# A change to a kernel

A Trainium2 kernel in raw Bass. Each change is traced through the code before it is run; then its result is given, and at the end why.

## The inputs

From the reference program:

~~~python
D_MODEL = 1024
BATCH = 1
SEQ = 2048
DEPTH = 1
DEC_BATCH = 8
DEC_SEQ = 8
PAST_LEN = 4096
PAGE_SIZE = 128
RET_HEADS = 4
RET_DK = 128
RET_DV = 128
RET_WIDTH = RET_HEADS * RET_DV
RET_CHUNK = 128
MLA_HEADS = 8
MLA_NOPE = 64
MLA_ROPE = 32
MLA_V = 64
MLA_WIDTH = MLA_HEADS * MLA_V
Q_LORA = 384
KV_LORA = 256
Q_BLOCK = 128
ROPE_BASE = 10000.0
EPS = 1e-6
N_IN = 2 * RET_HEADS * RET_DK + 2 * RET_WIDTH + Q_LORA + KV_LORA + MLA_ROPE + MLA_WIDTH + 2 * D_MODEL
kernel_name = 'retention_mla_gated_hybrid_step'
_drawn_inputs = setup_inputs
def setup_inputs(seed: int = 0) -> dict:
    key = jax.random.key(seed)
    ks = jax.random.split(key, 20)
    f32 = jnp.float32
    n_pages = PAST_LEN // PAGE_SIZE
    n_pool = (5 * DEC_BATCH * n_pages) // 4
    def nrm(k, shape, scale):
        return jax.random.normal(k, shape, f32) * scale
    x_prompt = nrm(ks[0], (BATCH, SEQ, D_MODEL), 1.0)
    x_sample = nrm(ks[1], (DEC_BATCH, DEC_SEQ, D_MODEL), 1.0)
    cache_kv_latent = nrm(ks[2], (DEPTH, n_pool, PAGE_SIZE, KV_LORA), 1.0)
    cache_k_rope = nrm(ks[3], (DEPTH, n_pool, PAGE_SIZE, MLA_ROPE), 1.0)
    state_retention = nrm(ks[4], (DEPTH, DEC_BATCH, RET_HEADS, RET_DK, RET_DV), 0.5)
    page_table = jax.random.permutation(ks[5], n_pool)[:DEC_BATCH * n_pages].reshape(DEC_BATCH, n_pages).astype(jnp.int32)
    norm_gain = 1.0 + nrm(ks[6], (DEPTH, D_MODEL), 0.02)
    w_in = nrm(ks[7], (DEPTH, D_MODEL, N_IN), D_MODEL ** -0.5)
    q_norm_gain = 1.0 + nrm(ks[8], (DEPTH, Q_LORA), 0.02)
    kv_norm_gain = 1.0 + nrm(ks[9], (DEPTH, KV_LORA), 0.02)
    w_uq = nrm(ks[10], (DEPTH, Q_LORA, MLA_HEADS * (MLA_NOPE + MLA_ROPE)), Q_LORA ** -0.5)
    w_uk = nrm(ks[11], (DEPTH, KV_LORA, MLA_HEADS, MLA_NOPE), KV_LORA ** -0.5)
    w_uv = nrm(ks[12], (DEPTH, KV_LORA, MLA_HEADS, MLA_V), KV_LORA ** -0.5)
    w_branch_ret = nrm(ks[13], (DEPTH, RET_WIDTH, D_MODEL), RET_WIDTH ** -0.5)
    w_branch_mla = nrm(ks[14], (DEPTH, MLA_WIDTH, D_MODEL), MLA_WIDTH ** -0.5)
    w_out = nrm(ks[15], (DEPTH, D_MODEL, D_MODEL), D_MODEL ** -0.5)
    final_norm_gain = 1.0 + nrm(ks[16], (D_MODEL,), 0.02)
    return {'x_prompt': x_prompt, 'x_sample': x_sample,
            'cache_kv_latent': cache_kv_latent, 'cache_k_rope': cache_k_rope,
            'state_retention': state_retention, 'page_table': page_table,
            'norm_gain': norm_gain, 'w_in': w_in, 'q_norm_gain': q_norm_gain,
            'kv_norm_gain': kv_norm_gain, 'w_uq': w_uq, 'w_uk': w_uk, 'w_uv': w_uv,
            'w_branch_ret': w_branch_ret, 'w_branch_mla': w_branch_mla, 'w_out': w_out,
            'final_norm_gain': final_norm_gain}
def setup_inputs(seed=0):
    import zlib
    import numpy as np
    out = dict(_drawn_inputs(seed))
    spreads = {}
    factors = {'cache_kv_latent': 7.208,
     'cache_k_rope': 8.0,
     'q_norm_gain': 8.0,
     'kv_norm_gain': 2.719,
     'final_norm_gain': 2.86}
    for name, (base, spread) in spreads.items():
        noise = np.random.default_rng([zlib.crc32(name.encode()), seed]).standard_normal(out[name].shape)
        drawn = base * np.exp(spread * noise) if base else spread * noise
        out[name] = __import__('jax').numpy.asarray(drawn.astype(out[name].dtype))
    for name, factor in factors.items():
        out[name] = (out[name] * factor).astype(out[name].dtype)
    return out
~~~

## The kernel

This version passes the check below. Parts that the changes do not touch are left out, as marked.

~~~python
import math
from contextlib import ExitStack
import numpy as np
import concourse.bass as bass
from concourse import mybir
F32 = mybir.dt.float32
F32R = mybir.dt.float32r
I32 = mybir.dt.int32
ALU = mybir.AluOpType
ACT = mybir.ActivationFunctionType
AX = mybir.AxisListType
ds = bass.ds
P = 128
D_MODEL, SEQ, DEC_B, DEC_T, PAST = 1024, 2048, 8, 8, 4096
PAGE = 128
RH, RD = 4, 128
NH, NOPE, ROPE, VD = 8, 64, 32, 64
QL, KL = 384, 256
QD = NOPE + ROPE
# ... lines 20 to 22 left out
NKT = D_MODEL // P
TILES = SEQ // P
# ... lines 25 to 28 left out
N_PAGES = PAST // PAGE
NEG = -1e30
def kit(nc, ctx):
# ... lines 32 to 38 left out
    def sb(name, shape, dt=F32):
        return ctx.enter_context(nc.sbuf_tensor(name, shape, dt))
    def ps(name, shape):
        return ctx.enter_context(nc.psum_tensor(name, shape, F32))
    def sem(name):
        taken.append(nc.alloc_semaphore(name))
        return taken[-1]
# ... lines 46 to 60 left out
    cp, sp = angles(ROPE)
# ... lines 62 to 84 left out
def front(nc, T):
    SEC = 4
    ST = SEQ // SEC
    PER = ST // P
# ... lines 89 to 92 left out
    NC = len(CTILES)
    QK_END, V_END, G_END = 2 * RH, NC - 24, NC - 20
    SLOTS = 2 * NC
    QC, KC = QL // P, KL // P
    CV, CQ, CK = 2 * RH, 3 * RH, 3 * RH + QC
    PE_TILE = 2 * RH + QC + KC
# ... lines 99 to 119 left out
    with ExitStack() as ctx:
        sb, ps, sem = kit(nc, ctx)
        def pair(name, shape):
            return sb(name + "_hi", shape, F32R), sb(name + "_lo", shape, F32R)
        ident, gain, ones = sb("a_ident", [P, P]), sb("a_gain", [P, NKT]), sb("a_ones", [P, 2])
# ... lines 125 to 168 left out
        st = sb("m_s", [P, RH, RD])
# ... lines 170 to 183 left out
        (first, consts, memset, halves, squared, squared_v, mean, rs, scaled, turned, h_his, h_los, w_his, w_los, z_mm, sig, z_v, z_a,
         p_in, p_hi, p_lo, pe_up) = (sem("a_" + x) for x in (
             "first consts memset halves squared squared_v mean rs scaled turned h_his h_los w_his w_los z_mm sig z_v z_a "
             "p_in p_hi p_lo pe_up").split())
        x_in, d_in = [sem(f"a_x_in{t}") for t in range(PER)], sem("a_d_in")
        w_in, z_st = [sem(f"a_w_in{u}") for u in range(2)], [sem(f"a_z_st{j}") for j in range(3)]
# ... lines 190 to 192 left out
        S = {x: sem("m_" + x) for x in names}
        zin_qk, zin_c, zin_g = (sem("m_zin_" + x) for x in "qk c g".split())
        st_ro, st_c, st_q, st_k, st_p, st_v, st_s, st_r = (sem("m_st_" + x) for x in "ro c q k p v s r".split())
        tabled, gathered = sem("d_tabled"), sem("d_gathered")
        lq_in, lq_nil, lq_hi, lq_lo, lq_q, lq_made, lq_oh, lq_ol, lq_st = (sem("l_" + x) for x in "in nil hi lo q made oh ol st".split())
        s_in, s_out = ([sem(f"d_{x}{u}") for u in range(2)] for x in ("s_in", "s_out"))
        s_high, s_low, s_cross, s_up, s_new, s_own, s_whole, vm_h, vm_l, sums, spread = (sem("d_" + x) for x in (
# ... lines 200 to 214 left out
        def stored(eng, i):
            if i >= 0:
                eng.wait_ge(z_st[i % 3], 16 * sum(2 if k < NC else 1 for k in range(i % 3, i + 1, 3)))
# ... lines 218 to 241 left out
        LAST = SLOTS * SEC + 2
# ... lines 243 to 254 left out
        def _(sp):
            def load_x(s):
                for t in range(PER):
                    if s:
                        sp.wait_ge(turned, NKT * s + 1)
                    sp.dma_start(xt[:, t], T["x_prompt"][(PER * s + t) * P:(PER * s + t + 1) * P, :]).then_inc(x_in[t], 16)
# ... lines 261 to 274 left out
            def gather(i):
# ... lines 276 to 279 left out
                rows = slice(k * PAGE, (k + 1) * PAGE)
                sp.dma_start(T["LAT"][b, rows], T["lat_pool"][ds(page, 1)].rearrange("a p c -> (a p) c")).then_inc(gathered, 16)
                sp.dma_start(T["PEK"][b, rows], T["pe_pool"][ds(page, 1)].rearrange("a p c -> (a p) c")).then_inc(gathered, 16)
# ... lines 283 to 288 left out
            def store_state(j):
                h, u = divmod(j, 2)
                sp.wait_ge(s_new, j + 1)
                sp.dma_start(T["st_s"][4 * u:4 * u + 4, h].rearrange("b d v -> d b v"), state[u]).then_inc(s_out[u], 16)
            def tile(e, k):
# ... lines 294 to 325 left out
                elif k == 5:
# ... lines 327 to 329 left out
                    if not sample:
                        done(sp, "ctl", e)
                        for x, src in ((1, pe_lo), (0, pe_hi)):
                            sp.dma_start(T["PE"][x, :, c], src[:].bitcast(F32)).then_inc(st_p, 16)
                elif k == 7:
                    done(sp, "qtl", e)
                    for x, src in enumerate((qd_hi[0:NOPE], qd_lo[0:NOPE]) if sample else (qt_hi[0:QD], qt_lo[0:QD])):
                        dst = T["QS"][x] if sample else T["QT"][:, x, :, c].rearrange("h d t -> d h t")
                        sp.dma_start(dst, src.bitcast(F32)).then_inc(st_q, 16)
                    if sample:
                        for x, src in enumerate((qd_hi, qd_lo)):
                            sp.dma_start(T["QR"][:, x], src[NOPE:QD].rearrange("r h t -> r (h t)").bitcast(F32)).then_inc(st_r, 16)
                elif k == 9 and not sample:
                    if prompt(e) % 2:
                        done(sp, "knl", e)
                        both = slice(c.start - P, c.stop)
                        for x, halves in enumerate((kn_hi, kn_lo)):
                            for y, src in enumerate(halves):
                                for o in range(2):
                                    dst = T["KT"].rearrange("(y a e) x d t -> y e x d a t", y=2, e=2)[y, o, x, :, :, both]
                                    sp.dma_start(dst, src[64 * o:64 * o + 64].bitcast(F32)).then_inc(st_k, 16)
                    done(sp, "vvl", e)
                    sp.dma_start(T["VS"][c], vs[:].bitcast(F32)).then_inc(st_v, 16)
                elif k == (30 if sample else 10):
                    done(sp, "rol", e)
                    for x, src in enumerate((ro_hi, ro_lo)):
                        sp.dma_start(T["ROT"][x, :, c].rearrange("(h p) t -> p h t", p=P), src[:, :, 0:w].bitcast(F32)).then_inc(st_ro, 16)
# ... lines 357 to 364 left out
            sp.dma_start(ident[:], T["ident"]).then_inc(first, 16)
# ... lines 366 to 371 left out
            for dst, src in ((decay[:], T["decay"][:, :, 0:P]), (keep[:], T["keep"]), (q_gain[:], T["q_norm_gain"]),
                             (kv_gain[:], T["kv_norm_gain"].to_broadcast([P, KL])), (gam[:], T["gam"]),
                             (decay_s[:], T["decay"][:, :, P:P + NS]), (keep_s[:], T["keep_dec"]), (row_of[:], T["row_of"])):
                sp.dma_start(dst, src).then_inc(consts, 16)
            for g in range(LAST):
# ... lines 377 to 386 left out
                    else:
                        sp.wait_ge(p_lo, k)
                    sp.dma_start(piece_raw(k), PIECES[k][2]).then_inc(p_in, 16)
                each_tile(g, tile)
                if 0 <= g - 8 < DEC_B * N_PAGES:
                    gather(g - 8)
                if g == LQ + 6:
                    done(sp, "rota", LQ_TILE - 1)
                    sp.dma_start(ukt_raw, T["w_ukt"]).then_inc(lq_in, 16)
                elif g == LQ + 14:
                    sp.wait_ge(lq_nil, 2)
                    sp.wait_ge(st_q, 32 * LQ_TILE)
                    for x in range(2):
# ... lines 400 to 412 stand in the diff
            sp.wait_ge(st_p, 32 * TILES)
            sp.wait_ge(st_q, 32 * (TILES + 1))
            sp.wait_ge(st_k, 64 * TILES)
            sp.wait_ge(st_v, 16 * TILES)
            sp.wait_ge(st_ro, 32 * (TILES + 1))
            for u in range(2):
                sp.wait_ge(s_out[u], 16 * RH)
            sp.wait_ge(st_s, 16)
            sp.wait_ge(st_r, 32)
            sp.wait_ge(lq_st, 16 * KC)
        def bc(ap, *shape):
            return ap.to_broadcast(list(shape))
        def over_heads(ap, heads):
# ... lines 426 to 431 left out
        def _(g_):
# ... lines 433 to 435 left out
            g_.memset(st[:], 0.0).then_inc(memset, 1)
            for x in (st_hi, st_lo):
                g_.memset(x[:].bitcast(F32), 0.0).then_inc(memset, 1)
            def power(s):
                g_.wait_ge(halves, 1)
                g_.wait_ge(mean, s + 1)
                if s == 0:
                    g_.tensor_tensor(rstd_x[0:NS, PER:PER + 1], ms[0:NS, PER:PER + 1], half[0:NS, 0:1], ALU.pow)
                else:
                    g_.wait_ge(scaled, PER * s + 1)
                g_.tensor_tensor(rstd_x[:, 0:PER], ms[:, 0:PER], half[:, 0:PER], ALU.pow).then_inc(rs, 1)
            def tile(e, k):
# ... lines 448 to 452 left out
                elif k == -4:
                    done(g_, "rota", e)
                    if e == 0:
                        g_.wait_ge(consts, 128)
                    g_.tensor_tensor(zqk, zqk, decay_s[:] if sample else decay[:], ALU.mult).then_inc(S["rotd"], 1)
                elif k == -2:
# ... lines 459 to 462 left out
                    g_.tensor_tensor(qk_lo[:, :, 0:w], zqk, qk_hi[:, :, 0:w].bitcast(F32), ALU.subtract).then_inc(S["qkl"], 1)
                elif k == -1:
                    done(g_, "cgh", e)
                    g_.tensor_tensor(cg_lo[:, :, 0:w], zcq, cg_hi[:, :, 0:w].bitcast(F32), ALU.subtract).then_inc(S["cgl"], 1)
# ... lines 467 to 474 left out
                elif k == (2 if sample else 3):
                    done(g_, "ah", e)
                    g_.tensor_tensor(a_lo[0:w, :, 0:w], am[0:w, :, 0:w], a_hi[0:w, :, 0:w].bitcast(F32), ALU.subtract).then_inc(S["al"], 1)
# ... lines 478 to 481 left out
                elif k == 7 and not sample:
                    done(g_, "sh", e)
                    g_.tensor_tensor(st_lo[:], st[:], st_hi[:].bitcast(F32), ALU.subtract).then_inc(S["sl"], 1)
                elif k == (29 if sample else 8):
                    done(g_, "roh", e)
                    g_.tensor_tensor(ro_lo[:, :, 0:w], zg[:, :, 0:w], ro_hi[:, :, 0:w].bitcast(F32), ALU.subtract).then_inc(S["rol"], 1)
# ... lines 488 to 490 left out
            def masked_values(j):
# ... lines 492 to 496 left out
                rows = bc(row_of[:, 4 * u:4 * u + 4].rearrange("p (a b) -> p a b", b=1), NS, 4, RD)
                for out, src, by in ((vm_hi, v_hi, vm_h), (vm_lo, v_lo, vm_l)):
                    g_.tensor_tensor(out, bc(src[0:NS, h:h + 1].bitcast(F32), NS, 4, RD), rows, ALU.mult).then_inc(by, 1)
# ... lines 500 to 510 left out
        def _(a):
            def square(s, n, t, x, rows, arrived):
                a.wait_ge(arrived, 16 * (s + 1))
                a.wait_ge(squared, 3 * min(s, 1) + 4 * max(s - 1, 0) + n)
                a.activation(junk_x[0:rows], x, ACT.Square, accum_out=ss[0:rows, t:t + 1]).then_inc(squared, 1)
# ... lines 516 to 558 left out
            def copy(out, src, name):
                a.activation(out, src, ACT.Copy).then_inc(S[name], 1)
# ... lines 561 to 564 left out
            def tile(e, k):
# ... lines 566 to 622 left out
                if k == 3 and not sample:
# ... lines 624 to 626 left out
                    if n:
                        a.wait_ge(st_p, 32 * n)
                    a.activation(pe_hi[:], bk[0:ROPE, B1, KL:KL + P], ACT.Copy)
                    copy(ct_hi[:, :, n % 2], bk[:, B1, 0:KL].rearrange("p (c t) -> p c t", c=KC), "cth")
                elif k == 5:
# ... lines 632 to 639 left out
                    for x in range(2):
                        out = qd_hi[0:NOPE] if sample else qt_hi[0:QD]
                        rows = slice(0, NOPE if sample else QD)
# ... lines 643 to 700 left out
            for g in range(LAST):
# ... lines 702 to 709 left out
                if k is not None:
                    a.wait_ge(p_in, 16 * (k + 1))
                    if k == 0:
                        a.wait_ge(consts, 128)
# ... lines 714 to 722 left out
                for c in range(KC):
                    if g == LQ + 22 + 2 * c:
                        a.wait_ge(lq_made, KC)
                        a.wait_ge(st_q, 32 * LQ_TILE)
                        a.activation(ql[c][:, :, 0:NS].rearrange("p b (h t) -> p h b t", h=NH),
                                     bk[:, B0 + c].rearrange("p (h b t) -> p h b t", h=NH, b=DEC_B), ACT.Copy).then_inc(lq_oh, 1)
# ... lines 729 to 732 left out
        def _(v):
# ... lines 734 to 756 left out
            def low_w(i):
                m = CTILES[i % NC][1]
                v.wait_ge(w_his, i + 1)
                low = w_hi[:, i % 2, :, m:2 * m] if i % NC == PE_TILE else w_lo[:, i % 2, :, 0:m]
# ... lines 761 to 780 left out
            def low(out, src, hi, name):
# ... lines 782 to 786 left out
            def tile(e, k):
# ... lines 788 to 862 left out
                    v.tensor_tensor(st[:], st[:], bc(gam[:].rearrange("p (a b) -> p a b", b=1), P, RH, RD), ALU.mult).then_inc(S["s2"], 1)
                elif k == 5:
                    done(v, "qth", e)
                    out, hi = (qd_lo[0:NOPE], qd_hi[0:NOPE]) if sample else (qt_lo[0:QD], qt_hi[0:QD])
                    rows = slice(0, NOPE if sample else QD)
# ... lines 868 to 895 left out
                if sample:
                    if k >= 6 and k % 2 == 0 and (k - 6) // 2 < UNITS:
                        j = (k - 6) // 2
                        v.wait_ge(s_high, j + 1)
                        v.tensor_tensor(ss_lo, state[j % 2], ss_hi.bitcast(F32), ALU.subtract).then_inc(s_low, 1)
# ... lines 901 to 936 left out
            for k in range(NKT):
                v.wait_ge(h_his, 2 * NKT)
                v.scalar_tensor_tensor(h_lo[:, k, ST:ST + NS], bk[:, 3, k * NS:(k + 1) * NS], gain[:, k:k + 1],
                                       h_hi[:, k, ST:ST + NS].bitcast(F32), ALU.mult, ALU.subtract).then_inc(h_los, 1)
            for g in range(LAST):
# ... lines 942 to 949 left out
                if k is not None:
                    v.wait_ge(p_hi, k + 1)
                    if k == 0:
                        v.wait_ge(consts, 128)
                    v.scalar_tensor_tensor(PIECES[k][1], piece_raw(k), q_gain[:, k:k + 1] if k < QC else 1.0, PIECES[k][0].bitcast(F32),
                                           ALU.mult, ALU.subtract).then_inc(p_lo, 1)
# ... lines 956 to 962 left out
                if g == LQ + 15:
                    v.wait_ge(lq_hi, 1)
                    v.tensor_tensor(ukt_lo, ukt_raw, ukt_hi.bitcast(F32), ALU.subtract).then_inc(lq_lo, 1)
                for c in range(KC):
                    if g == LQ + 23 + 2 * c:
                        v.wait_ge(lq_oh, c + 1)
                        v.tensor_tensor(ql[c][:, :, NS:2 * NS].rearrange("p b (h t) -> p h b t", h=NH),
                                        bk[:, B0 + c].rearrange("p (h b t) -> p h b t", h=NH, b=DEC_B),
                                        ql[c][:, :, 0:NS].rearrange("p b (h t) -> p h b t", h=NH).bitcast(F32),
                                        ALU.subtract).then_inc(lq_ol, 1)
# ... lines 973 to 976 left out
        def _(p):
            def turn(s, k):
# ... lines 979 to 984 left out
                else:
                    p.wait_ge(scaled, PER)
# ... lines 987 to 1031 left out
            def tile(e, k):
# ... lines 1033 to 1086 left out
                elif k == 3 and not sample:
# ... lines 1088 to 1090 left out
                    p.transpose(bk[0:ROPE, B1, KL:KL + P], ke[:], ident[:]).then_inc(S["ct"], 1)
                elif k == 4 and not sample:
# ... lines 1093 to 1096 left out
                    i.then_inc(S["st"], 1)
# ... lines 1098 to 1169 left out
            p.wait_ge(scaled, PER + 1)
# ... lines 1171 to 1174 left out
            for g in range(LAST):
                project(g)
                each_tile(g, tile)
                if g == LQ + 20:
# ... lines 1179 to 1182 left out
                    for c in range(KC):
                        for x in range(NH // 2):
                            w = slice(c * P, (c + 1) * P)
# ... lines 1186 to 1188 left out
def attend_paged(nc, T, ident, head, uv, ol):
    G, NG = 4, N_PAGES // 4
    W = G * PAGE
    NU = NG // 2 + 1
    with ExitStack() as ctx:
        sb, ps, sem = kit(nc, ctx)
        ones = sb("p_ones", [NS, P])
        hide = sb("p_hide", [NS, DEC_T])
        lat, pe = sb("p_lat", [P, 2, N_PAGES, KL]), sb("p_pe", [P, 2, N_PAGES, ROPE])
        lat_n, pe_n = sb("p_lat_n", [DEC_T, 2, KL]), sb("p_pe_n", [DEC_T, 2, ROPE])
        flip = sb("p_flip", [P, 2])
        qb = [sb(f"p_qb{u}", [P, 4, P], F32R) for u in range(2)]
        twice = [sb(f"p_twice{u}", [P, 2 * P]) for u in range(2)]
        lt = [[sb(f"p_lt{x}{u}", [P, 2, W], F32R) for x in range(2)] for u in range(2)]
        rt = [sb(f"p_rt{u}", [P, 2 * PAGE], F32R) for u in range(2)]
        low_q = sb("p_low_q", [NS, 2, W])
        sc = sb("p_sc", [P, 2, PAST // 2 + DEC_T])
        mx, nm = sb("p_mx", [P, 2, NU + 1]), sb("p_nm", [P, 2])
        prob = sb("p_prob", [P, 2, W])
        total, den, rinv, dg = sb("p_total", [P, 2, NU + 1]), sb("p_den", [NS, 1]), sb("p_rinv", [NS, 1]), sb("p_dg", [NS, NS])
        pt = [sb(f"p_pt{u}", [P, 2, G, P], F32R) for u in range(2)]
        nat = [[sb(f"p_nat{x}{u}", [P, G, KL], F32R) for x in range(2)] for u in range(3)]
        oc, rs = sb("p_oc", [P, KL]), sb("p_rs", [P, NS])
        fold, own = sb("p_fold", [P, NS]), sb("p_own", [P, 2, NH, DEC_T])
        uv_raw = lat[:, 0, 0:4].rearrange("p (c a) n -> p c (a n)", c=2)
        bk = ps("p_bank", [P, 8, 512])
        groups, units = "qk low sa two nl pv".split(), "ex tp pth ptl nhv".split()
        seqs = "nha mxn mxs nma nm tc den rcp dg of oc rs pr fh fin".split()
        thirds = "tq lth ltl".split()
        S = {x: sem("p_" + x) for x in groups + units + seqs + thirds}
# ... lines 1219 to 1225 stand in the diff
            if not (isinstance(b, int) and PER * b + j < -2):
                eng.wait_ge(S[name], PER * b + (j + 3))
        def third(eng, name, b, j, c):
            if PER * b + j >= 0:
                eng.wait_ge(S[name], 3 * PER * b + (3 * j + c + 3))
        def unit(eng, name, b, m):
            if NU * b + m >= 0:
                eng.wait_ge(S[name], NU * b + m + 3)
        def last_of(m):
            return 2 * m + 1 if m + 1 < NU else NG
        def opens(t):
            x = at(t)
            if x and (x[2] % 2 == 0):
                return x[0], x[1], x[2] // 2
        def seq(eng, name, b):
            if not (isinstance(b, int) and b < -2):
                eng.wait_ge(S[name], b + 3)
        LAG = PER + 2
        N = PER * DEC_B
        def at(t):
            b, j = divmod(t, PER)
            return (b, b % 2, j) if 0 <= t < N else None
        def ended(t):
            x = at(t)
            return x[0] if x and x[2] == NG else None
        def parity(u, j):
            return (PER * u + j) % 2
        def keys(j):
# ... lines 1254 to 1264 stand in the diff
                else:
                    sp.wait_ge(q_nil, b + 1)
                sp.dma_start(qb[u][:, 0:2].bitcast(F32), T["QL"][b]).then_inc(q_in[u], 16)
                for k in range(G):
                    sp.dma_start(qb[u][ROPE * k:ROPE * k + ROPE, 2 + k // 2].rearrange("r (x n) -> r x n", x=2).bitcast(F32), T["QR"][:, :, b * NS:(b + 1) * NS]).then_inc(q_in[u], 16)
            def load(b, u):
                for j in range(NG):
                    if j == 1:
# ... lines 1273 to 1281 stand in the diff
                sp.dma_start(pe_n[:, u], T["pe_s"][ds(b * DEC_T, DEC_T), :]).then_inc(zin[u][NG], 16)
            load(0, 0)
            load(1, 1)
            for r in range(1, DEC_B // 2):
                load(2 * r, 0)
                load(2 * r + 1, 1)
            for x in range(2):
                sp.dma_start(head[x][0:NOPE].bitcast(F32), T["KT"][0, x]).then_inc(head_in, 16)
                sp.dma_start(head[x][NOPE:QD].bitcast(F32), T["PE"][x]).then_inc(head_in, 16)
                sp.dma_start(head[2 + x][0:QD].bitcast(F32), T["QT"][0, x]).then_inc(head_in, 16)
            grp(sp, "nl", DEC_B - 2, NG)
            sp.dma_start(uv_raw, T["w_uv"].rearrange("(c p) n -> p c n", p=P)).then_inc(uv_in, 16)
# ... lines 1294 to 1299 stand in the diff
            def copy_keys(b, u, j):
                g.wait_ge(zin[u][j], 32 * (b // 2 + 1))
                third(g, "tq", b, j - 2, 0)
                two = twice[parity(u, j)]
                if j < NG:
                    src = pe[:, u, j * G:(j + 1) * G].rearrange("p k (x r) -> p k x r", x=1).to_broadcast([P, G, 2, ROPE])
                    g.tensor_copy(two[:].rearrange("p (k x r) -> p k x r", k=G, x=2), src).then_inc(S["two"], 1)
                else:
                    src = pe_n[:, u:u + 1].to_broadcast([DEC_T, 4, ROPE])
# ... lines 1309 to 1314 stand in the diff
                    g.wait_ge(S["nha"], NG // 2 * b + j // 2 + 3)
                else:
                    unit(g, "nhv", b, j // 2)
                g.tensor_tensor(nat[t % 3][1][0:rows, 0:n], src, nat[t % 3][0][0:rows, 0:n].bitcast(F32), ALU.subtract).then_inc(S["nl"], 1)
            copy_keys(0, 0, 0)
            copy_keys(0, 0, 1)
            for t in range(N + LAG):
                x = at(t + 2)
                if x:
                    copy_keys(*x)
                x = at(t - LAG + 1)
                if x:
                    values_low(*x)
        def side(u, m):
# ... lines 1329 to 1334 stand in the diff
                s = parity(u, j)
                rw = 2 * PAGE if j < NG else DEC_T
                grp(a, "qk", b, j - 2)
                third(a, "tq", b, j, 0)
                a.activation(rt[s][:, 0:rw], bk[:, 2, 0:rw], ACT.Copy, scale=flip[:, 0:1]).then_inc(S["lth"], 1)
                for c in range(2):
                    third(a, "tq", b, j, 1 + c)
                    a.activation(lt[s][0][:, c, 0:w], bk[:, c, 0:w], ACT.Copy).then_inc(S["lth"], 1)
            def exps(b, u, m):
                rows, w = (P, W) if m + 1 < NU else (NS, DEC_T)
                s = side(u, m)
                if b == 0 and m == 0:
                    a.wait_ge(ready, 3)
                if m == 0:
                    seq(a, "nm", b)
                    seq(a, "den", b - 2)
                unit(a, "tp", b, m - 2)
                a.activation(prob[0:rows, s, 0:w], sc[0:rows, u, m * W:m * W + w], ACT.Exp, bias=nm[0:rows, u:u + 1],
                             accum_out=total[0:rows, u, m:m + 1]).then_inc(S["ex"], 1)
            def probs_high(b, u, m):
                s = side(u, m)
                unit(a, "tp", b, m)
                bb, mm = divmod(NU * b + m - 2, NU)
                grp(a, "pv", bb, last_of(mm))
                if m + 1 < NU:
                    a.activation(pt[s][:, :, :, 0:NS].rearrange("p g k q -> p k g q"),
                                 bk[:, 5].rearrange("p (k g q) -> p k g q", k=G, g=2), ACT.Copy).then_inc(S["pth"], 1)
                else:
                    a.activation(pt[s][0:DEC_T, 0, 0, 0:NS], bk[0:DEC_T, 5, 0:NS], ACT.Copy).then_inc(S["pth"], 1)
            def values_high(b, u, j):
                third(a, "tq", b, j, 2)
                grp(a, "pv", b, j - 3)
                a.activation(nat[j % 3][0][:], lat[:, u, j * G:(j + 1) * G], ACT.Copy).then_inc(S["nha"], 1)
            def low_rows(b, u, j):
                w, n = keys(j)
                s = parity(u, j)
                grp(a, "qk", b, j)
                grp(a, "sa", b, j - 2)
                a.activation(low_q[:, s, 0:w], bk[64:128, 3 + s, 0:w], ACT.Copy).then_inc(S["low"], 1)
            keys_high(0, 0, 0)
            for t in range(N + LAG + 2):
# ... lines 1376 to 1382 stand in the diff
                    grp(a, "pv", b, NG)
                    seq(a, "of", b - 1)
                    a.activation(oc[:], bk[:, 6, 0:KL], ACT.Copy).then_inc(S["oc"], 1)
                if opens(t - LAG):
                    probs_high(*opens(t - LAG))
                if opens(t - LAG + 1):
                    exps(*opens(t - LAG + 1))
                x = at(t - LAG + 1)
                if x and x[2] % 2:
                    values_high(*x)
                if at(t):
# ... lines 1394 to 1399 stand in the diff
            def keys_low(b, u, j):
                w, n = keys(j)
                s = parity(u, j)
                rw = 2 * PAGE if j < NG else DEC_T
                third(v, "lth", b, j, 0)
                v.scalar_tensor_tensor(rt[s][:, 0:rw], bk[:, 2, 0:rw], flip[:, 1:2], rt[s][:, 0:rw].bitcast(F32), ALU.mult,
                                       ALU.add).then_inc(S["ltl"], 1)
                for c in range(2):
                    third(v, "lth", b, j, 1 + c)
                    v.tensor_tensor(lt[s][1][:, c, 0:w], bk[:, c, 0:w], lt[s][0][:, c, 0:w].bitcast(F32), ALU.subtract).then_inc(S["ltl"], 1)
            def values_high(b, u, j):
                w, n = keys(j)
                rows = P if j < NG else DEC_T
                src = lat[:, u, j * G:(j + 1) * G] if j < NG else lat_n[:, u:u + 1]
# ... lines 1414 to 1419 stand in the diff
                if m + 1 < NU:
                    low, high = (pt[s][:, :, :, e * NS:e * NS + NS].rearrange("p g k q -> p k g q") for e in (1, 0))
                    v.tensor_tensor(low, bk[:, 5].rearrange("p (k g q) -> p k g q", k=G, g=2), high.bitcast(F32),
                                    ALU.subtract).then_inc(S["ptl"], 1)
                else:
                    v.tensor_tensor(pt[s][0:DEC_T, 0, 0, NS:2 * NS], bk[0:DEC_T, 5, 0:NS], pt[s][0:DEC_T, 0, 0, 0:NS].bitcast(F32),
                                    ALU.subtract).then_inc(S["ptl"], 1)
            def whole(b, u, j):
                w, n = keys(j)
                s = parity(u, j)
                grp(v, "low", b, j)
                m, e = divmod(j, 2)
                unit(v, "ex", b - 2, m)
                rows = slice(e * NS, e * NS + NS)
                dst = sc[rows, u, m * W:m * W + w]
                if j == 0:
                    seq(v, "nm", b - 2)
                if j < NG:
                    v.tensor_tensor_reduce(dst, bk[0:NS, 3 + s, 0:w], low_q[:, s, 0:w], 1.0, -3e38, ALU.add, ALU.max,
                                           mx[rows, u, m:m + 1]).then_inc(S["sa"], 1)
                else:
                    v.tensor_tensor(dst, bk[0:NS, 3 + s, 0:w], low_q[:, s, 0:w], ALU.add).then_inc(masked, 1)
                    grp(v, "sa", b, NG - 1)
                    v.tensor_reduce(mx[0:NS, u, NU:NU + 1], mx[NS:P, u, 0:NG // 2], AX.X, ALU.max).then_inc(S["mxn"], 1)
                    v.wait_ge(masked, b + 1)
                    v.tensor_tensor(dst, dst, hide[:], ALU.add).then_inc(S["sa"], 1)
                    grp(v, "sa", b, j)
                    v.tensor_reduce(mx[0:NS, u, m:m + 1], dst, AX.X, ALU.max).then_inc(S["mxs"], 1)
                    seq(v, "mxn", b)
                    seq(v, "mxs", b)
                    unit(v, "ex", b - 2, NU - 1)
                    v.tensor_reduce(nm[0:NS, u:u + 1], mx[0:NS, u], AX.X, ALU.max, negate=True).then_inc(S["nma"], 1)
                    v.tensor_reduce(nm[NS:P, u:u + 1], mx[0:NS, u], AX.X, ALU.max, negate=True).then_inc(S["nm"], 1)
            def inverse(b, u):
                unit(v, "ex", b, NU - 1)
                v.tensor_reduce(total[0:NS, u, NU:NU + 1], total[NS:P, u, 0:NG // 2], AX.X, ALU.add).then_inc(S["tc"], 1)
                seq(v, "rcp", b - 1)
                seq(v, "tc", b)
                v.tensor_reduce(den[:], total[0:NS, u], AX.X, ALU.add).then_inc(S["den"], 1)
                seq(v, "den", b)
                seq(v, "dg", b - 1)
                v.reciprocal(rinv[:], den[:]).then_inc(S["rcp"], 1)
                seq(v, "rcp", b)
# ... lines 1463 to 1473 stand in the diff
                                rs[:].rearrange("p (c h t) -> p c h t", c=1, h=NH).to_broadcast([P, 2, NH, DEC_T]),
                                ALU.mult).then_inc(S["pr"], 1)
                seq(v, "pr", b)
                high, low = (ol[:, x, :, :, b * DEC_T:(b + 1) * DEC_T] for x in range(2))
                v.tensor_copy(high, own[:]).then_inc(S["fh"], 1)
                seq(v, "fh", b)
                v.tensor_tensor(low, own[:], high.bitcast(F32), ALU.subtract).then_inc(S["fin"], 1)
            keys_low(0, 0, 0)
            for t in range(N + LAG + 2):
                x = at(t + 1)
                if x:
                    keys_low(*x)
                if opens(t - LAG + 1):
                    values_high(*at(t - LAG + 1))
                if opens(t - LAG):
                    probs_low(*opens(t - LAG))
                if at(t):
                    whole(*at(t))
                b = ended(t - LAG)
                if b is not None:
                    inverse(b, b % 2)
                b = ended(t - LAG - 2)
                if b is not None:
# ... lines 1497 to 1502 stand in the diff
                third(p, "ltl", b, j - 1, 0)
                p.wait_ge(zin[u][j], 32 * (b // 2 + 1))
                grp(p, "two", b, j)
                two = twice[parity(u, j)]
                if j < NG:
                    for k in range(2):
                        i = p.transpose(bk[:, 2, k * PAGE:(k + 1) * PAGE], two[:, k * P:(k + 1) * P], ident[:])
                else:
                    i = p.transpose(bk[:, 2, 0:DEC_T], two[0:DEC_T, 0:P], ident[0:DEC_T, 0:DEC_T])
                i.then_inc(S["tq"], 1)
                for c in range(2):
                    third(p, "ltl", b, j - 1, 1 + c)
                    if j < NG:
                        for k in range(G):
                            i = p.transpose(bk[:, c, k * PAGE:(k + 1) * PAGE], lat[:, u, j * G + k, c * P:(c + 1) * P], ident[:])
                    else:
                        i = p.transpose(bk[:, c, 0:DEC_T], lat_n[:, u, c * P:(c + 1) * P], ident[0:DEC_T, 0:DEC_T])
                    i.then_inc(S["tq"], 1)
            def scores(b, u, j):
# ... lines 1522 to 1524 left out
                third(p, "ltl", b, j, 2)
                grp(p, "sa", b, j - 2)
# ... lines 1527 to 1532 left out
                                 start=False, stop=(k == n - 1))
                i.then_inc(S["qk"], 1)
            def turn_probs(b, u, m):
                s = side(u, m)
                unit(p, "ex", b, m)
                unit(p, "ptl", b, m - 1)
                if m + 1 < NU:
                    for k in range(G):
                        i = p.transpose(bk[:, 5, k * P:(k + 1) * P], prob[:, s, k * PAGE:(k + 1) * PAGE], ident[:])
                else:
                    i = p.transpose(bk[0:DEC_T, 5, 0:NS], prob[0:NS, s, 0:DEC_T], ident[0:NS, 0:NS])
                i.then_inc(S["tp"], 1)
            def values(b, u, j):
                w, n = keys(j)
# ... lines 1547 to 1553 stand in the diff
                    for x in range(2):
                        i = p.matmul(bk[:, 6, 0:KL], pt[s][0:rows, j % 2, k], nat[j % 3][x][0:rows, k], start=(j + k + x == 0),
                                     stop=(j == NG and x == 1))
                i.then_inc(S["pv"], 1)
            def result(b):
                seq(p, "oc", b)
                seq(p, "fin", b - 1)
                for c in range(2):
                    p.matmul(bk[:, 7, c * NS:(c + 1) * NS], oc[:, c * P:(c + 1) * P], fold[:], start=True, stop=True)
                seq(p, "dg", b)
                p.matmul(bk[:, 7, 2 * NS:3 * NS], ones[:], dg[:], start=True, stop=True).then_inc(S["of"], 1)
            turn(0, 0, 0)
            for t in range(N + LAG + 2):
# ... lines 1567 to 1569 left out
                if opens(t - LAG):
                    turn_probs(*opens(t - LAG))
# ... lines 1572 to 1576 left out
                b = ended(t - LAG - 2)
                if b is not None:
                    result(b)
                if at(t - LAG - 1):
                    values(*at(t - LAG - 1))
def attend(nc, T, early, ident, head, vt0, w_raw, uv, ol):
    G = 4
    NGR = TILES // G + 1
    HS = TILES // 2
    PAIR = 2 * HS
    LATE = 8
    with ExitStack() as ctx:
        sb, ps, sem = kit(nc, ctx)
        kt = [[t[0:QD] for t in head[0:2]], [sb(f"t_kt{x}", [QD, SEQ], F32R) for x in range(2)]]
        qt = [[t[0:QD] for t in head[2:4]], [sb(f"t_qt{x}", [QD, SEQ], F32R) for x in range(2)]]
        vt = [vt0[:].rearrange("p (t v) -> p t v", v=2 * VD), sb("t_vt", [P, TILES, 2 * VD], F32R)]
        prob = sb("t_prob", [P, 2, NGR, G * P])
        pt = sb("t_pt", [P, 4, G, 2, P], F32R)
        hide = sb("t_hide", [P, G * P])
        mx, nm = sb("t_mx", [P, 2, NGR]), sb("t_nm", [P, 2, 2])
        total = sb("t_total", [P, NH, TILES, TILES // G])
        den, rinv = sb("t_den", [P, NH * TILES]), sb("t_rinv", [P, P])
# ... lines 1599 to 1604 left out
        by_group, by_tile, by_step = "qk mxs ex tp hi lo".split(), "nm".split(), "pv oc ad".split()
        CR = {**{x: 10 for x in by_group}, **{x: 4 for x in by_tile}, **{x: PAIR for x in by_step}}
        S = {x: sem("t_" + x) for x in CR}
        zin = [sem(f"t_zin{u}") for u in range(2)]
        vin, ready = [sem(f"t_vin{u}") for u in range(2)], sem("t_ready")
        gate_in, made, gated, ao_h, ao_l, ao_st, ro_in, first_in, joined, opened = (sem("t_" + x) for x in "gate_in made gated ao_h ao_l ao_st ro_in first_in joined opened".split())
        stored = [sem(f"t_stored{x}") for x in range(2)]
        w_in, w_high, w_low, hide_in = sem("t_w_in"), sem("t_w_high"), sem("t_w_low"), sem("t_hide_in")
        added, flipped, inverted, kept = sem("t_added"), sem("t_flipped"), sem("t_inverted"), sem("t_kept")
# ... lines 1614 to 1640 left out
        def _(sp):
            sp.dma_start(hide[:], T["hide"]).then_inc(hide_in, 16)
            for x in S:
                sp.sem_inc(S[x], CR[x])
            def load(r, u):
                step_done(sp, "pv", r, HS * (u + 1) - 1 - PAIR)
                h = 2 * r + u
                for x in range(2) if h else ():
                    sp.dma_start(kt[u][x][0:NOPE].bitcast(F32), T["KT"][h, x]).then_inc(zin[u], 16)
                    sp.dma_start(kt[u][x][NOPE:QD].bitcast(F32), T["PE"][x]).then_inc(zin[u], 16)
                    sp.dma_start(qt[u][x][:].bitcast(F32), T["QT"][h, x]).then_inc(zin[u], 16)
# ... lines 1652 to 1682 left out
        def _(g):
            g.memset(total[:], 0.0).then_inc(ready, 1)
            def fetch(i):
                w, src, c = early[i]
# ... lines 1687 to 1690 left out
                g.dma_start(w_raw[:], T[src][c * P:(c + 1) * P, :].rearrange("(a p) n -> p a n", p=P)).then_inc(w_in, 16)
            def split(i):
                w, src, c = early[i]
                g.wait_ge(w_in, 16 * i + 16)
                g.tensor_copy(w[0], w_raw[:]).then_inc(w_high, 1)
                g.wait_ge(w_high, i + 1)
                g.tensor_tensor(w[1], w_raw[:], w[0].bitcast(F32), ALU.subtract).then_inc(w_low, 1)
                g.wait_ge(w_low, i + 1)
# ... lines 1699 to 1714 left out
        def _(a):
            def step(r, g, first, mid, last):
# ... lines 1717 to 1723 left out
                def exps(e, k0=0, k1=NGR):
# ... lines 1725 to 1727 left out
                    tile_done(a, "nm", r, g + 1, e)
                    for j in range(lo + k0, min(hi, lo + k1)):
# ... lines 1730 to 1733 left out
                        a.activation(prob[:, s, j, 0:n], bk[:, j, 0:n], ACT.Exp, bias=nm[:, s, e:e + 1],
                                     accum_out=total[:, h, t, first_k // G:first_k // G + 1]).then_inc(S["ex"], 1)
# ... lines 1736 to 1740 left out
                def out_copy():
# ... lines 1742 to 1745 left out
                    a.activation(ot[:, n % 2], bk[:, 7].rearrange("p (e x q) -> p e x q", e=2, x=2)[:, :, 1], ACT.Copy).then_inc(S["oc"], 1)
# ... lines 1747 to 1766 left out
            a.wait_ge(ready, 1)
            over(a, step, sample_gate)
        @block.vector
        def _(v):
            def step(r, g, first, mid, last):
                def low(j):
# ... lines 1773 to 1775 left out
                    v.tensor_tensor(pt[:, c % 4, 0:n, 1], bk[:, 5 + c % 2, 0:n * P].rearrange("p (m q) -> p m q", q=P),
                                    pt[:, c % 4, 0:n, 0].bitcast(F32), ALU.subtract).then_inc(S["lo"], 1)
                s = (g + 1) % 2
                def peak(j):
# ... lines 1780 to 1782 left out
                        tile_done(v, "nm", r, g - 1, 1)
                    if k0 + n == t + 1:
                        x = bk[:, j, 0:n * P]
                        v.tensor_tensor_reduce(x, x, hide[:, (G - n) * P:G * P], 1.0, -3e38, ALU.add, ALU.max,
                                               mx[:, s, j:j + 1]).then_inc(S["mxs"], 1)
                    else:
                        v.tensor_reduce(mx[:, s, j:j + 1], bk[:, j, 0:n * P], AX.X, ALU.max).then_inc(S["mxs"], 1)
                    b0, b1 = of_tile(g + 1, e)
                    if j + 1 == b1:
                        group_done(v, "mxs", r, g + 1, j)
                        group_done(v, "ex", r, g - 1, NGR - 1)
                        v.tensor_reduce(nm[:, s, e:e + 1], mx[:, s, b0:b1], AX.X, ALU.max, negate=True).then_inc(S["nm"], 1)
# ... lines 1795 to 1798 left out
                if not first and mid:
                    group_done(v, "ex", r, g, NGR - 1)
                    v.tensor_reduce(den[:], total[:].rearrange("p h t k -> p (h t) k"), AX.X, ALU.add).then_inc(added, 1)
# ... lines 1802 to 1823 left out
            def sample_gate():
# ... lines 1825 to 1830 left out
                v.tensor_tensor(ao_lo.bitcast(F32R), ao, ao_hi, ALU.subtract).then_inc(ao_l, 1)
# ... lines 1832 to 1838 left out
        def _(p):
# ... lines 1840 to 1845 left out
            def step(r, g, first, mid, last):
                def scores(j):
# ... lines 1848 to 1850 left out
                    if j == 0 and (g + 1) % HS == 0:
                        loads = r + (g + 1) // PAIR + u
                        if loads:
                            p.wait_ge(zin[u], 16 * 6 * loads)
# ... lines 1855 to 1857 left out
                    i.then_inc(S["qk"], 1)
                def turn(j):
# ... lines 1860 to 1864 left out
                    i.then_inc(S["tp"], 1)
                def values(g, j):
# ... lines 1867 to 1879 left out
                    if j == NGR - 1:
                        i.then_inc(S["pv"], 1)
# ... lines 1882 to 1907 left out
def merge(nc, T, wr, wm, wo_hi, ro0, gm):
    W = 2 * P
# ... lines 1910 to 1913 left out
    with ExitStack() as ctx:
        sb, ps, sem = kit(nc, ctx)
# ... lines 1916 to 1933 left out
        S = {k: sem("y_" + k) for k in per}
# ... lines 1935 to 1964 left out
        def _(sp):
            for k in per:
                sp.sem_inc(S[k], CR[k])
            def weights(i):
                c = 2 * i
                src = "w_out"
# ... lines 1971 to 1996 left out
            def load(n):
# ... lines 1998 to 2000 left out
                for k in range(DC):
                    if k >= 2 or n:
                        at(sp, "mul", n, k - 2)
                    for e in range(2):
                        rows = MG0 + e * D_MODEL + k * P
# ... lines 2006 to 2034 left out
                    g.tensor_tensor(rstd[0:p, :], ms[0:p, :], half[0:p, :], ALU.pow).then_inc(S["rs"], 1)
# ... lines 2036 to 2105 left out
                    v.scalar_tensor_tensor(x, x, rstd[0:p, :], fgain[0:p, :], ALU.mult, ALU.mult).then_inc(S["fin"], 1)
# ... lines 2107 to 2148 left out
def hybrid_step(nc, T):
# ... lines 2150 to 2152 left out
        T[name] = nc.dram_tensor("between_" + name, shape, F32).ap()
    front(nc, T)
    with ExitStack() as ctx:
# ... lines 2156 to 2158 left out
        ident = sb("k_ident", [P, P])
# ... lines 2160 to 2194 left out
    arrays, T = {}, {}
    for name, x in ins.items():
        a = arrays[f"in_{name}"] = _np.ascontiguousarray(x)
        T[name] = nc.dram_tensor(f"in_{name}", a.shape, _mybir.dt.from_np(a.dtype), kind="ExternalInput").ap()
    for name, shape, _ in OUTS:
        T[name] = nc.dram_tensor(f"out_{name}", shape, _mybir.dt.float32, kind="ExternalOutput").ap()
# ... lines 2201 to 2203 left out
~~~

## The check

Each version is built for the chip and then run in the instruction-level simulator with its race detector on. The run must end, and the outputs must be finite and agree with the reference within bounds. A version can fail by a data race, a semaphore race, a deadlock, NaN or inf, wrong values, a read of memory that it has not written, or a refusal by the build. The simulator fills memory that was never written with NaN and refuses most reads of bytes that still belong to an earlier tile.

## Change 1, to the kernel above

~~~diff
--- before.py
+++ after.py
@@ -400,13 +400,14 @@
                         for e in range(2):
                             pairs = T["QS"][x].rearrange("d (a e) t -> d e a t", e=2)
                             sp.dma_start(qz[x][NOPE * e:NOPE * e + NOPE, :, e].bitcast(F32), pairs[:, e]).then_inc(lq_q, 16)
+                elif g == LAST - 4:
+                    sp.wait_ge(S["s2"], TILES)
+                    sp.dma_start(T["st_p"].rearrange("h d v -> d h v"), st[:]).then_inc(st_s, 16)
                 elif g == LQ + 28:
                     sp.wait_ge(lq_ol, KC)
                     for c in range(KC):
                         sp.dma_start(T["QL"][:, :, c].rearrange("b p n -> p b n"), ql[c][:].bitcast(F32)).then_inc(lq_st, 16)
             sp.wait_ge(gathered, 32 * DEC_B * N_PAGES)
-            sp.wait_ge(S["s2"], TILES)
-            sp.dma_start(T["st_p"].rearrange("h d v -> d h v"), st[:]).then_inc(st_s, 16)
             for k in range(3):
                 stored(sp, NC * SEC - 1 - k)
             sp.wait_ge(st_c, 32 * (TILES + 1))
@@ -1219,7 +1220,8 @@
         zin = [[sem(f"p_zin{u}{j}") for j in range(NG + 1)] for u in range(2)]
         q_in, q_nil = [sem(f"p_q_in{u}") for u in range(2)], sem("p_q_nil")
         head_in, uv_in, uv_high, uv_low = (sem("p_" + x) for x in "head_in uv_in uv_high uv_low".split())
-        consts, ready, masked = sem("p_consts"), sem("p_ready"), sem("p_masked")
+        consts, ready, masked, low_v = sem("p_consts"), sem("p_ready"), sem("p_masked"), sem("p_low_v")
+        SHARED = [2, 4, 6]
         block = ctx.enter_context(nc.Block())
         PER = NG + 1
         def grp(eng, name, b, j):
@@ -1254,11 +1256,12 @@
             return (W, G) if j < NG else (DEC_T, 1)
         @block.sync
         def _(sp):
-            for x in S:
-                sp.sem_inc(S[x], 2)
-            sp.dma_start(ident[:], T["ident"]).then_inc(consts, 16)
-            sp.dma_start(hide[:], T["hide_dec"]).then_inc(consts, 16)
-            sp.dma_start(flip[:], T["flip"]).then_inc(consts, 16)
+            def keys_in(b, u, j):
+                rows = slice(j * W, (j + 1) * W)
+                sp.dma_start(lat[:, u, j * G:(j + 1) * G], T["LAT"][b, rows].rearrange("(p k) c -> p k c", k=G)).then_inc(zin[u][j], 16)
+                sp.dma_start(pe[:, u, j * G:(j + 1) * G], T["PEK"][b, rows].rearrange("(p k) r -> p k r", k=G)).then_inc(zin[u][j], 16)
+            for j in range(2):
+                keys_in(0, 0, j)
             def queries(b, u):
                 if b >= 2:
                     grp(sp, "qk", b - 2, NG)
@@ -1273,9 +1276,8 @@
                         queries(b, u)
                     if b >= 2:
                         grp(sp, "nl", b - 2, j)
-                    rows = slice(j * W, (j + 1) * W)
-                    sp.dma_start(lat[:, u, j * G:(j + 1) * G], T["LAT"][b, rows].rearrange("(p k) c -> p k c", k=G)).then_inc(zin[u][j], 16)
-                    sp.dma_start(pe[:, u, j * G:(j + 1) * G], T["PEK"][b, rows].rearrange("(p k) r -> p k r", k=G)).then_inc(zin[u][j], 16)
+                    if b or j >= 2:
+                        keys_in(b, u, j)
                 if b >= 2:
                     grp(sp, "nl", b - 2, NG)
                 sp.dma_start(lat_n[:, u], T["lat_s"][ds(b * DEC_T, DEC_T), :]).then_inc(zin[u][NG], 16)
@@ -1294,6 +1296,8 @@
             sp.wait_ge(head_in, 96)
         @block.gpsimd
         def _(g):
+            for x in "two nl".split():
+                g.sem_inc(S[x], 2)
             for u in range(2):
                 g.memset(qb[u][:, 2:4].bitcast(F32), 0.0).then_inc(q_nil, 1)
             g.memset(ones[:], 1.0).then_inc(ready, 1)
@@ -1309,6 +1313,8 @@
                     g.tensor_copy(two[0:DEC_T, 0:P].rearrange("p (x r) -> p x r", x=4), src).then_inc(S["two"], 1)
             def values_low(b, u, j):
                 w, n = keys(j)
+                if b == DEC_B - 1 and j in SHARED:
+                    return
                 rows, t = P if j < NG else DEC_T, PER * b + j
                 src = lat[:, u, j * G:(j + 1) * G] if j < NG else lat_n[:, u:u + 1]
                 if j % 2:
@@ -1329,6 +1335,11 @@
             return (NU * u + m) % 2
         @block.scalar
         def _(a):
+            a.dma_start(ident[:], T["ident"]).then_inc(consts, 16)
+            a.dma_start(flip[:], T["flip"]).then_inc(consts, 16)
+            a.dma_start(hide[:], T["hide_dec"]).then_inc(consts, 16)
+            for x in "lth low oc ex pth nha".split():
+                a.sem_inc(S[x], 2)
             a.wait_ge(consts, 48)
             def keys_high(b, u, j):
                 w, n = keys(j)
@@ -1376,7 +1387,7 @@
                 if at(t + 1):
                     keys_high(*at(t + 1))
                 b = ended(t - LAG - 2)
-                if b == DEC_B - 2:
+                if t == N + LAG:
                     a.wait_ge(uv_in, 16)
                     a.activation(uv[:, 0], uv_raw, ACT.Copy).then_inc(uv_high, 1)
                 if b is not None:
@@ -1394,6 +1405,8 @@
                     low_rows(*at(t))
         @block.vector
         def _(v):
+            for x in "ltl sa mxn mxs nma nm tc den rcp dg rs pr fh fin ptl nhv".split():
+                v.sem_inc(S[x], 2)
             v.wait_ge(consts, 48)
             for e in range(2):
                 v.tensor_copy(fold[NS * e:NS * e + NS], ident[NS * e:NS * e + NS, NS * e:NS * e + NS]).then_inc(ready, 1)
@@ -1414,6 +1427,9 @@
                 third(v, "tq", b, j, 2)
                 grp(v, "pv", b, j - 3)
                 v.tensor_copy(nat[j % 3][0][0:rows, 0:n], src).then_inc(S["nhv"], 1)
+                if b == DEC_B - 1 and j in SHARED:
+                    unit(v, "nhv", b, j // 2)
+                    v.tensor_tensor(nat[j % 3][1][:], src, nat[j % 3][0][:].bitcast(F32), ALU.subtract).then_inc(low_v, 1)
             def probs_low(b, u, m):
                 s = side(u, m)
                 unit(v, "pth", b, m)
@@ -1463,11 +1479,11 @@
                 seq(v, "of", b - 1)
                 v.tensor_scalar(dg[:], ident[0:NS, 0:NS], rinv[:], None, ALU.mult).then_inc(S["dg"], 1)
             def result(b):
-                seq(v, "of", b)
-                seq(v, "fin", b - 1)
                 if b == DEC_B - 1:
                     v.wait_ge(uv_high, 1)
                     v.tensor_tensor(uv[:, 1], uv_raw, uv[:, 0].bitcast(F32), ALU.subtract).then_inc(uv_low, 1)
+                seq(v, "of", b)
+                seq(v, "fin", b - 1)
                 v.tensor_copy(rs[:], bk[:, 7, 2 * NS:3 * NS]).then_inc(S["rs"], 1)
                 seq(v, "rs", b)
                 v.tensor_tensor(own[:], bk[:, 7, 0:2 * NS].rearrange("p (c h t) -> p c h t", c=2, h=NH),
@@ -1497,6 +1513,8 @@
                     result(b)
         @block.tensor
         def _(p):
+            for x in "tq qk tp pv of".split():
+                p.sem_inc(S[x], 2)
             p.wait_ge(consts, 48)
             p.wait_ge(ready, 3)
             def turn(b, u, j):
@@ -1547,7 +1565,12 @@
                 s = side(u, j // 2)
                 rows = P if j < NG else DEC_T
                 unit(p, "ptl", b, j // 2)
-                grp(p, "nl", b, j)
+                if b == DEC_B - 1 and j in SHARED:
+                    p.wait_ge(low_v, SHARED.index(j) + 1)
+                elif b == DEC_B - 1:
+                    p.wait_ge(S["nl"], PER * b + j + 3 - sum(x < j for x in SHARED))
+                else:
+                    grp(p, "nl", b, j)
                 if j == 0:
                     seq(p, "oc", b - 1)
                 for k in range(n):
~~~

### Trace

1. The hunks in order.
- front, sync: the `st_p` store and its wait `S["s2"] >= TILES` move from after the loop to a branch `g == LAST - 4`, ahead of the `LQ + 28` branch.
- paged, semaphores: `low_v` is added, with `SHARED = [2, 4, 6]`.
- sync: the `sem_inc` loop and the three constant loads go; `keys_in` is added and called first for j = 0, 1 of batch 0; `load` skips those two.
- gpsimd: pre-increments `two nl`; `values_low` returns early for b = 7, j in SHARED.
- scalar: loads `ident`, `flip`, `hide`; pre-increments six; the `uv` high copy moves to `t == N + LAG`.
- vector: pre-increments sixteen; adds the low half into `nat[j % 3][1]` for SHARED; in `result` the `uv` low half moves above the `of` and `fin` waits.
- tensor: pre-increments five; `values` waits on `low_v` or a shifted `nl`.

2. Does `st` hold its final value at the store? The wait is still `sp.wait_ge(S["s2"], TILES)`, and s2 is incremented by `v.tensor_tensor(st[:], st[:], bc(gam...` once per prompt tile. It is the same threshold as the old store used, so the data is the same. `st_s >= 16` is still waited at the end. The DMA reads SBUF and writes the output tensor, which nothing else printed touches.

3. Can the early wait block sync while s2 still needs sync? `LAST = SLOTS * SEC + 2`. N_IN is 5280. With V_END at 8 + 4 + 3 + 2 + 1 = 18 column tiles, NC is 42, so SLOTS = 84, LAST = 338 and the branch is g = 334. Section 3 begins near g = 252, and its q, k and v column tiles are the early ones. s2 comes just before k == 5 of each tile. `each_tile` and its placement of tiles are left out, as is LQ. If LQ + 28 were 334, the `elif` would swallow the QL store and `lq_st` would never reach 32. The printed lines show neither case, so a residual risk stays here.

4. Is every member of S pre-incremented exactly once, and on its own producer? S has 6 + 5 + 15 + 3 = 29 names. The lists have gpsimd 2, scalar 6, vector 16 and tensor 5, which is 29.
- gpsimd: `two` by `tensor_copy`, `nl` by the subtraction.
- scalar: `lth`, `low`, `oc`, `ex`, `pth` and `nha` are all on `a.activation`.
- vector: `ltl`, `sa`, `mxn`, `mxs`, `nma`, `nm`, `tc`, `den`, `rcp`, `dg`, `rs`, `pr`, `fh`, `fin`, `ptl`, `nhv` are all on `v.`.
- tensor: `tq`, `qk`, `tp`, `pv`, `of`.

Each +2 stands ahead of its own engine's first work increment, so a wait for 3 means 2 + 1 from one engine.

5. Can the start-up waits form a cycle? Scalar's `keys_high(0, 0, 0)` waits `qk >= 1`; tensor's `sem_inc` precedes all its waits. Scalar issues the constant DMAs before `a.wait_ge(consts, 48)`. Vector and tensor increment before their waits on consts, and gpsimd before its first wait. No increment sits behind a wait, so this closes.

6. Do all readers of the constants still wait for full arrival? Three DMAs give 48; scalar, vector and tensor each wait 48. The Trainium skill's DMA page says that only the full count means the data has landed, and 48 is the full sum of all three. ACT may issue plain DMAs. Printed gpsimd work reads none of these buffers.

7. Keys for batch 0. `keys_in(0, 0, 0)` and `(0, 0, 1)` bring `zin[0][0]` and `zin[0][1]` to 32 each. In `load(0, 0)`, `if b or j >= 2` skips j = 0, 1 and `queries` still runs at j == 1. For b = 1, b is truthy, so all eight load. For b = 2, j = 0: the `nl` wait precedes `keys_in`, then `zin[0][0]` reaches 64 = 32 * (2 // 2 + 1). LAT and PEK are complete, since front ends with `sp.wait_ge(gathered, 32 * DEC_B * N_PAGES)`.

8. `nl` in the last batch. NG = 8, PER = 9. After b = 6, nl = 2 + 63 = 65. In b = 7 gpsimd runs j = 0, 1, 3, 5, 7, 8, giving 66, 67, 68, 69, 70, 71. Tensor waits `63 + j + 3 - sum(x < j)`: j = 0: 66; 1: 67; 3: 69 - 1 = 68; 5: 71 - 2 = 69; 7: 73 - 3 = 70; 8: 74 - 3 = 71. All are exact. Do other waits expect the old total? Sync waits for batches up to b - 2 = 5, then `grp(sp, "nl", DEC_B - 2, NG)` = 54 + 8 + 3 = 65, reached at the end of b = 6. None is short.

9. `low_v`: vector's `values_high` runs for even j, through `opens`. In b = 7, j = 2, 4, 6 give 1, 2, 3; tensor waits `SHARED.index(j) + 1` = 1, 2, 3. One producer, so it is exact.

10. Is the vector's new read of `nat[j % 3][0]` ordered after its own write? The vector page says the DRAIN does not make a same-engine read-after-write safe. `unit(v, "nhv", b, j // 2)` at b = 7, j = 2 waits 35 + 1 + 3 = 39, and nhv is 2 + 35 + 2 = 39 after this copy. The fresh high half is complete.

11. Who else touches `nat[j % 3][1]`? gpsimd's slot is t % 3 with t = 63 + j, equal to j % 3.
- j = 2, slot 2: the last user was b = 6, j = 8. `grp(v, "pv", 7, -1)` waits 65, which includes it; tensor had waited for gpsimd's `nl` there.
- j = 5, slot 2: gpsimd waits `nha`; scalar raised it after `grp(a, "pv", b, 2)`, and tensor's `values` of j = 2 came after `low_v` 1. Vector's write and tensor's read both precede.
- j = 4, slot 1: pv of j = 1. gpsimd j = 7 waits `nha`, behind pv of 4.
- j = 6, slot 0: pv of j = 3.
- j = 8, slot 2: `nhv` behind pv of 5.

The high halves follow the same chain: scalar's j = 5 and 7 writes wait for pv of 2 and 4, after vector finished reading.

12. Operands of the new op: src `lat[:, 1, 4j:4j+4]` is [128, 4, 256], matching both nat tiles; both inputs start at partition 0, so the vector page's different-quadrant hang does not arise. The F32R output with fp32 inputs has gpsimd's form. The keys are resident: `third(v, "tq", b, j, 2)` is ahead, and tensor waited `zin` before it. Nothing reloads u = 1 after b = 7.

13. `uv` timing. N = 72, LAG = 11, the loop ends at t = 84. Scalar's copy is at t = 83; vector's `result(7)` is at t = 84 (71 + 13). Sync issues `uv_raw` after nl = 65, independent of that copy. Vector waits `uv_high` 1 before reading `uv[:, 0]` and does not hold back scalar's t = 83. Tensor's `result(7)` waits `oc` from scalar's t = 84, and `fin` of b = 6 from vector's t = 75. There is no cycle.

14. `uv_raw` overlays `lat[:, 0, 0:4]`, the first keys of batch 6. nl = 65 stands behind every value split of batch 6, and these stand behind `tq`. Batch 7 and vector's new reads use u = 1. There is no overlap. No PSUM bank changes user: the moved vector op is SBUF only.

15. Weighing. The riskiest new access is vector's write to `nat[..][1]`, shared with gpsimd; it closes by `grp(v, "pv", b, j - 3)` on entry and by `p.wait_ge(low_v, ...)` on exit. The counts are exact throughout. What remains is the unseen placement of g = 334 against the last s2 and LQ + 28; failure there would be a hang. The forecast is a pass.

Verdict before the run: it passes the check (chance of passing: 84 in 100).

### Result

The version passed the check. It also gave the right result on a Trainium2 chip.

## Why change 1 passed

A near version failed with a semaphore race:

~~~text
SemaphoreRace: Activation (I-17789) waits for semaphore $126 p_tq >= 3, which can be met by SP (I-17170) (incremented it to 2), PE (I-19947) (incremented it to 3) and also by PE (I-19947) (incremented it to 3), PE (I-19951) (incremented it to 4), PE (I-19955) (incremented it to 5): on hardware the wait may pass after either.
~~~

From that version to this one:

~~~diff
--- before.py
+++ after.py
@@ -1263,6 +1263,4 @@
             for j in range(2):
                 keys_in(0, 0, j)
-            for x in S:
-                sp.sem_inc(S[x], 2)
             def queries(b, u):
                 if b >= 2:
@@ -1299,4 +1297,6 @@
         @block.gpsimd
         def _(g):
+            for x in "two nl".split():
+                g.sem_inc(S[x], 2)
             for u in range(2):
                 g.memset(qb[u][:, 2:4].bitcast(F32), 0.0).then_inc(q_nil, 1)
@@ -1339,4 +1339,6 @@
             a.dma_start(flip[:], T["flip"]).then_inc(consts, 16)
             a.dma_start(hide[:], T["hide_dec"]).then_inc(consts, 16)
+            for x in "lth low oc ex pth nha".split():
+                a.sem_inc(S[x], 2)
             a.wait_ge(consts, 48)
             def keys_high(b, u, j):
@@ -1404,4 +1406,6 @@
         @block.vector
         def _(v):
+            for x in "ltl sa mxn mxs nma nm tc den rcp dg rs pr fh fin ptl nhv".split():
+                v.sem_inc(S[x], 2)
             v.wait_ge(consts, 48)
             for e in range(2):
@@ -1510,4 +1514,6 @@
         @block.tensor
         def _(p):
+            for x in "tq qk tp pv of".split():
+                p.sem_inc(S[x], 2)
             p.wait_ge(consts, 48)
             p.wait_ge(ready, 3)
~~~

The weakest place is the `+2` that every counter in `S` carries. Waits such as `eng.wait_ge(S[name], 3 * PER * b + (3 * j + c + 3))` assume it is already in the count.

Before the change, sync ran `sp.sem_inc(S[x], 2)` and then started the three constant loads. Tensor's `p.wait_ge(consts, 48)` therefore put its work behind the offsets.

The near version issued `ident`, `flip` and `hide` from scalar but left the offsets on sync, so `consts` no longer ordered them. Its message shows this for `p_tq >= 3`: SP's increment to 2 plus one PE increment meets it, and so do three PE increments (I-19947, I-19951, I-19955) without SP's. Those three are likely the three `i.then_inc(S["tq"], 1)` of `turn(0, 0, 0)`. In the second case scalar's wait no longer means the first transpose alone.

Here `for x in "tq qk tp pv of".split(): p.sem_inc(S[x], 2)` stands on tensor, ahead of its work, and the gpsimd, scalar and vector blocks follow suit, while sync adds none: gpsimd 2, scalar 6, vector 16, tensor 5, which is all 29 names. Each counter has one producing engine, so a value of 3 has one meaning. The deciding rule, that a wait must not be meetable by different increments, comes from the message.

The trace in hindsight. Step 4 decided it: 2 + 6 + 16 + 5 = 29 names, each offset on the engine that does the counting, ahead of its work. The recounts hold: `nl` stands at 65 after batch 6 and tensor's last wait is 71; `nhv` is 39 at b = 7, j = 2; the loop ends at t = 84, with the `uv` copy at 83. Step 3 rested on the left-out value of `LQ` and placement of `each_tile`; the pass settles that `g == LAST - 4` neither hangs nor displaces the `QL` store in this build. Step 15 named the shared `nat` write as riskiest, while the near run failed on the offsets, which steps 4 and 5 had already closed.

To carry over. When loads that several engines wait on move to another queue, check which semaphore offsets that wait also ordered, and that each offset is still ordered before the counter's first work increment, as it is when the counter's own producer adds it first.
